# A change to a kernel

A Trainium2 kernel in raw Bass. Each change is traced through the code before it is run; then its result is given, and at the end why.

## The inputs

From the reference program:

~~~python
D_MODEL = 1024
BATCH = 1
SEQ = 128
DEPTH = 2
DEC_BATCH = 1
DEC_SEQ = 256
PAST_LEN = 128
GRID_W = 64
HEAD_DIM = 64
DIFF_HEADS = 4
GQA_HEADS = 8
GQA_KV_HEADS = 2
GQA_GROUP = GQA_HEADS // GQA_KV_HEADS
DIFF_WIDTH = DIFF_HEADS * 2 * HEAD_DIM
GQA_WIDTH = GQA_HEADS * HEAD_DIM
KV_WIDTH = GQA_KV_HEADS * HEAD_DIM
MIX_WIDTH = DIFF_WIDTH + GQA_WIDTH
IN_COLS = 3 * DIFF_WIDTH + GQA_WIDTH + 2 * KV_WIDTH
IN_SPLITS = (DIFF_WIDTH, 2 * DIFF_WIDTH, 3 * DIFF_WIDTH,
             3 * DIFF_WIDTH + GQA_WIDTH, 3 * DIFF_WIDTH + GQA_WIDTH + KV_WIDTH)
D_FF = 2816
N_EXPERTS = 8
TOP_K = 2
N_DENSE = (DEPTH + 1) // 2
N_MOE = DEPTH // 2
Q_BLOCK = 128
ROPE_THETA = 10000.0
EPS = 1e-6
DEEPNORM_ALPHA = (2 * DEPTH) ** 0.25
DEEPNORM_BETA = (8 * DEPTH) ** -0.25
kernel_name = "hybrid_diffusion_diffattn_gqa_moe_step"
~~~

The reference program's inputs, by name, type and shape:

~~~text
x_prompt: float32 [1, 128, 1024]
x_sample: float32 [1, 256, 1024]
cache_a_k: float32 [1, 2, 128, 4, 2, 64]
cache_a_v: float32 [1, 2, 128, 4, 128]
cache_b_k: float32 [1, 2, 128, 2, 64]
cache_b_v: float32 [1, 2, 128, 2, 64]
c: float32 [1, 1024]
c_ctx: float32 [1024]
w_ada: float32 [2, 1024, 6144]
b_ada: float32 [2, 6144]
w_in: float32 [2, 1024, 2304]
w_out: float32 [2, 1024, 1024]
diff_lambda: float32 [2, 4, 64]
diff_subln: float32 [2, 128]
qk_norm_gain: float32 [2, 2, 64]
ln_gain: float32 [2, 2, 1024]
ln_bias: float32 [2, 2, 1024]
w_ffn_gate: float32 [1, 1024, 2816]
w_ffn_up: float32 [1, 1024, 2816]
w_ffn_down: float32 [1, 2816, 1024]
w_router: float32 [1, 1024, 8]
w_moe_gate: float32 [1, 8, 1024, 2816]
w_moe_up: float32 [1, 8, 1024, 2816]
w_moe_down: float32 [1, 8, 2816, 1024]
~~~

## The kernel

This version passes the check below. Parts that the changes do not touch are left out, as marked.

~~~python
import math
from contextlib import ExitStack
import numpy as np
import concourse.bass as bass
from concourse import mybir
F32 = mybir.dt.float32
F32R = mybir.dt.float32r
I32 = mybir.dt.int32
ALU = mybir.AluOpType
ACT = mybir.ActivationFunctionType
AX = mybir.AxisListType.X
P = 128
D = 1024
KD = D // P
DEPTH = 2
NT = 3
# ... lines 17 to 24 left out
FC = 256
# ... lines 26 to 31 left out
TOKENS = NT * P
# ... lines 33 to 42 left out
C_ID, C_UP, C_ONES = 0, 128, 256
# ... lines 44 to 47 left out
C_IOTA = 984
SLOTS = 992
HALF_SLOTS = SLOTS // 2
C_PART = C_IOTA + HALF_SLOTS
# ... lines 52 to 54 left out
C_END = C_ORDER + 3 * 8
SLOTS_PADDED = 1152
FS = 512
NSUPER = 6
HALVES = 33
AHEAD = 16
GRANULES = 33
GU_GRANULES = 22
D_GRANULES = 10
LOADS = 4
# ... lines 65 to 69 left out
T_KIND, T_BASE, T_REST, T_PART, T_ROW, T_EVEN, T_ODD = [TABLE * k for k in range(7)]
ROWS_MAX = 1248
STORES = 48
WIDEST = 320
HI_SLOTS = 7
SUBS = 66
RAWS = 7
RESTS = 22
# ... lines 78 to 84 stand in the diff
    if tail:
        out.append((tail, P * groups, 2 * groups, 0))
    if partner:
        out.append((partner, WIDEST, 2 * groups + (tail > 0), 1))
    return out
def steps_of(blocks, paired):
    out = []
    for n, (at, sc, role) in enumerate(supers_of(paired)):
# ... lines 93 to 95 left out
        halves = [[(n, at, sc, b, h) for b in full] for h in range(2 if sc < NSUPER - 1 else 1)]
        small = [(n, at, sc, b, 0) for b in small]
# ... lines 98 to 100 left out
def is_split(ng):
    return ng in (1, 2)
def subs_of(steps, blocks):
    out, place = [], {}
    last = {step[0:1] + step[4:5]: k for k, step in enumerate(steps) if blocks[step[3]][0] == 0}
    for k in range(1, len(steps) + 1):
        new = []
        for kind, m, count in (("gu", k, 4), ("d", k - 1, 2)):
            if 0 < m < len(steps):
                n, at, sc, b, h = steps[m]
                if blocks[b][0] == 0 and (kind, n, h) not in place:
                    new.append(((last[n, h] + (kind == "d"), kind == "d"), kind, count, n, at, sc, h))
        for _, kind, count, n, at, sc, h in sorted(new):
            place[kind, n, h] = len(out)
            out += [(kind, k, n, at, sc, h, j) for j in range(count)]
# ... lines 116 to 126 left out
def part_view(parts, sub):
    kind, _, _, at, sc, h, j = sub
    if kind == "d":
        pos, r = d_granule(at, sc, 2 * h + j)
    elif sc < NSUPER - 1:
        return parts[(at + j) % GRANULES][2].rearrange("p (q f) -> p q f", q=4)[:, :, FC * h:FC * h + FC]
    else:
        pos, r = at + j // 2, j % 2
    return parts[pos % GRANULES][r].rearrange("p (q f) -> p q f", q=4)
def half_view(buffers, pos, r):
    at = (2 * (pos % GRANULES) + r) % HALVES
    return buffers[:, D * at:D * at + D]
def whole_view(buffers, pos):
    at = 2 * (pos % GRANULES) % HALVES
    return buffers[:, D * at:D * at + 2 * D]
def sub_view(buffers, sub):
    kind, _, _, at, sc, h, j = sub
    if kind == "d":
        pos, r = d_granule(at, sc, 2 * h + j)
        return pos, half_view(buffers, pos, r).rearrange("p (q f) -> p q f", q=4)
    if sc < NSUPER - 1:
        pos = at + j
        return pos, whole_view(buffers, pos).rearrange("p (q f) -> p q f", q=4)[:, :, FC * h:FC * h + FC]
    pos = at + j // 2
# ... lines 151 to 154 left out
def gu_granule(at, sc, kc):
    return (at + kc // 2, kc % 2) if sc < NSUPER - 1 else (at + kc // 4, kc % 4)
# ... lines 157 to 159 left out
    sc, q = divmod(pos, 6)
    kind = "gu" if q < (4 if sc < NSUPER - 1 else 2) else "d"
# ... lines 162 to 165 left out
def tail_tokens(tail):
    return {0: 0, 1: 32, 2: 64}[tail]
# ... lines 168 to 188 left out
    pos = np.arange(2 * P)
# ... lines 190 to 215 left out
def build(nc, x_prompt, x_sample, cache_a_k, cache_a_v, cache_b_k, cache_b_v, c, c_ctx, w_ada,
# ... lines 217 to 220 left out
    with ctx:
# ... lines 222 to 227 left out
        def sem(name):
            return ctx.enter_context(nc.semaphore(name))
# ... lines 230 to 237 left out
        ring = sb_pieces(["ring"], [HALVES * D], F32, False)[0]
# ... lines 239 to 249 left out
        cst, cst_parts = sb_two("cst", [P, C_END])
        x = sb("x", [P, NT, D])
        hT, hT_parts = sb_two("hT", [P, KD, TOKENS])
# ... lines 253 to 292 left out
        where = sb("where", [P, NT, 2])
# ... lines 294 to 296 left out
        base = sb("base", [P, NE])
# ... lines 298 to 318 left out
        proj_in_hi = scratch_parts[:, 5632:8704].rearrange("p (k t) -> p k t", k=KD)
        pT = scratch[:, 7168:8704].rearrange("p (s c k) -> p s c k", s=2, c=2)
        hid_e = cst[:, C_IOTA:C_IOTA + 512].rearrange("p (s f) -> p s f", s=2)
        hidT_e = cst[:, C_COS:C_COS + 512].rearrange("p (s f) -> p s f", s=2)
# ... lines 323 to 327 left out
        o_flat = o[:, :, :].rearrange("p i d -> p (i d)")
        ffn_in_hi = o_parts[:, :, :].rearrange("p i d -> p (i d)").rearrange("p (k t) -> p k t", k=KD)
        ln_par = o_flat[:, 0:2 * D].rearrange("p (a d) -> p a d", a=2)
        mixed = o_flat[:, 2 * D:3 * D]
        early_rows = small[:, 0:D]
        hT_hi = o_parts[:, :, :].rearrange("p i d -> p (i d)")[:, 0:2 * D].rearrange("p (k t) -> p k t", k=KD)
# ... lines 334 to 337 left out
        ln_par_end = [half_view(ring, 17, 0), half_view(ring, 17, 1)]
        mixed_end = hT[:, :, :].rearrange("p k t -> p (k t)")[:, 0:D]
        turned = small[:, 0:4 * NE * NE].rearrange("p (n a e) -> p n a e", n=4, a=NE)
        compared = small[:, 4 * NE * NE:6 * NE * NE].rearrange("p (n a e) -> p n a e", n=2, a=NE)
        in_turn = small[:, 6 * NE * NE:7 * NE * NE].rearrange("p (a e) -> p a e", a=NE)
        before = small[:, 7 * NE * NE:8 * NE * NE].rearrange("p (a e) -> p a e", a=NE)
        rope_a = o_flat[:, 0:512]
        rope_b = o_flat[:, 512:1024]
# ... lines 346 to 351 stand in the diff
        h_table = nc.dram_tensor("h_table", (SLOTS_PADDED, D), F32, kind="Internal").ap()
        x_kept = nc.dram_tensor("x_kept", (P, NT * D), F32, kind="Internal").ap()
        y_rows = nc.dram_tensor("y_rows", (ROWS_MAX + 4 * P, D), F32, kind="Internal").ap()
        ps = ctx.enter_context(nc.psum_tensor("ps", [P, 8, 512], F32))
        ident = cst[:, C_ID:C_ID + P]
# ... lines 357 to 372 left out
        xT_mm = sem("xT_mm")
# ... lines 374 to 395 left out
        gu_mm = sem("gu_mm")
# ... lines 397 to 414 left out
        chosen_ready = sem("chosen_ready")
        prefix_mm = sem("prefix_mm")
        sched_ready = sem("sched_ready")
# ... lines 418 to 423 stand in the diff
        x_back = sem("x_back")
        rows_landed = sem("rows_landed")
        base_turned = sem("base_turned")
        base_act = sem("base_act")
        base_dve = sem("base_dve")
# ... lines 429 to 431 left out
        ring_landed = [sem(f"ring_landed{k}") for k in range(GRANULES)]
        gu_freed = sem("gu_freed")
# ... lines 434 to 445 left out
        rows_cleared = sem("rows_cleared")
# ... lines 447 to 455 left out
        def ada_piece(l, j):
            src = w_ada[l].rearrange("(p k) n -> p k n", k=KD)[:, :, 512 * j:512 * j + 512]
# ... lines 458 to 501 left out
        def ffn_part(q):
            ch, part = divmod(q, 3)
# ... lines 504 to 512 left out
        def expert_loop(eng, at_top, run):
# ... lines 514 to 520 left out
            with nc.body(f"{name}_top", valid_engines=on):
                t = nc.snap(count, min_val=0, max_val=NE - 1)
                variant = eng.value_load(sched[0:1, bass.ds(t + T_KIND, 1)], min_val=0, max_val=last)
                def hint(lo, hi):
# ... lines 525 to 528 left out
                    with eng.If(variant < mid + 1):
                        hint(lo, mid)
                    with eng.If(variant > mid):
                        hint(mid + 1, hi)
                hint(0, last)
                at_top(t, variant)
                tested = list(range(len(SINGLES), last + 1)) + list(range(len(SINGLES)))
                for k in tested[:-1]:
                    eng.br_eq(variant, k, on_true=f"{name}_size{k}", on_false=f"{name}_not{k}").branch_hint(ahead[k])
                    nc.switch_bb(f"{name}_not{k}")
                eng.br(f"{name}_size{tested[-1]}").branch_hint(ahead[tested[-1]])
            for k, (ng, tail, partner) in enumerate(VARIANTS):
                with nc.body(f"{name}_size{k}", valid_engines=on):
                    back = eng.mark_branch_hint_location()
                    top = NE - 2 if partner else NE - 1
                    run(nc.snap(count, min_val=0, max_val=top), ng, tail, partner)
# ... lines 545 to 551 left out
        def _(sp):
# ... lines 553 to 556 left out
            for k, ((kind, src, w), release) in enumerate(gu_plan):
# ... lines 558 to 565 left out
                else:
                    load_chunk(slot, w_ffn_gate[0], w_ffn_up[0], src)
                    for ch in ([] if src == 0 else [src - 1] if src < NCH - 1 else [src - 1, src]):
                        if ch == 0:
                            sp.wait_ge(out_mm, 6)
                        if ch >= D_SLOTS:
                            sp.wait_ge(chunk_done, ch - D_SLOTS + 1)
                        sp.dma_start(down_view(ch % D_SLOTS), down_src(w_ffn_down[0], ch)).then_inc(
# ... lines 574 to 580 stand in the diff
                    for a, src in enumerate((w_moe_gate[0, e], w_moe_up[0, e])):
                        sp.dma_start(whole_view(ring, pos).rearrange("p (k a f) -> p k a f", k=nk, a=2)[:, :, a, :],
                                     src.rearrange("(k p) f -> p k f", p=P)[:, nk * q:nk * q + nk, FS * sc:FS * sc + w]
                                     ).then_inc(landed, 16)
                else:
                    for f in range(2):
                        r0 = FS * sc + FC * q + P * f
                        sp.dma_start(half_view(ring, pos, f), w_moe_down[0, e][r0:r0 + P, :]).then_inc(landed, 16)
            def freed(t, pos):
                kind, _, _, k = granule_of(pos)
                if kind == "gu":
                    sp.wait_ge(gu_freed, t * GU_GRANULES + (k + 1))
                elif pos == GRANULES - 1:
# ... lines 594 to 596 left out
            def experts_of(t):
                return [sp.value_load(sched[0:1, bass.ds(t + at, 1)], min_val=0, max_val=NE - 1)
                        for at in (T_EVEN, T_ODD)]
# ... lines 600 to 608 left out
            with nc.Fori(0, NE - 1, engines=[sp.engine], hint_back_edge=True) as t:
                now = experts_of(t)
                for pos in range(AHEAD, GRANULES):
# ... lines 612 to 614 left out
                for pos in range(AHEAD):
                    freed(t, pos + GRANULES - AHEAD)
                    load_granule(then, pos)
            now = experts_of(NE - 1)
            for pos in range(AHEAD, GRANULES):
# ... lines 620 to 627 left out
        def _(pool):
# ... lines 629 to 653 left out
            pool.dma_start(cond_raw[:, 0, :], c_ctx.rearrange("(p k) -> p k", k=KD)).then_inc(cond_loaded, 16)
            pool.dma_start(cond_raw[:, 1, :], c[0].rearrange("(p k) -> p k", k=KD)).then_inc(cond_loaded, 16)
            pool.wait_ge(pads_cleared, 2)
            pool.dma_start(bada[0:12, :], b_ada[0].rearrange("(j n) -> j n", n=512)).then_inc(bada_loaded, 16)
            pool.dma_start(cst[:, :], consts).then_inc(first_loaded, 16)
# ... lines 659 to 661 left out
            for l in range(DEPTH):
# ... lines 663 to 667 left out
                pool.wait_ge(qkv_copied, 15 * l + 15)
                pool.dma_start(new_a_k[0, l].rearrange("t h c d -> t (h c d)"), qkv[:, 0, AK:AV]).then_inc(stored, 16)
                pool.dma_start(new_a_v[0, l].rearrange("t h d -> t (h d)"), qkv[:, 0, AV:BQ]).then_inc(stored, 16)
# ... lines 671 to 686 stand in the diff
                pool.wait_ge(x_ready, 6 * l + 3)
                if l == 0:
                    pool.wait_ge(ada_mm, 12)
                    pool.dma_start(bada[0:12, :], b_ada[1].rearrange("(j n) -> j n", n=512)).then_inc(bada_loaded, 16)
# ... lines 691 to 696 stand in the diff
            pool.wait_ge(slots_ready, 1)
            for i, n in ((2, 4), (0, 6), (1, 6)):
                pool.wait_ge(hTok_copied, n)
                for a in range(2):
                    pool.indirect_dma_start(h_table[:, :], bass.IndirectOffsetOnAxis(ap=slot_at[:, i, a:a + 1], axis=0),
                                            h_rows[:, i, :], None).then_inc(rows_scattered, 16)
# ... lines 703 to 707 left out
            for i in range(NT):
                if i:
                    pool.wait_ge(folded, 2 * i)
                pool.indirect_dma_start(early_rows, None, y_rows[0:ROWS_MAX, :],
                                        bass.IndirectOffsetOnAxis(ap=row_at[:, 0, i:i + 1], axis=0)
                                        ).then_inc(early_landed[i], 16)
            pool.wait_ge(gu_freed, (NE - 1) * GU_GRANULES + granule_of(18)[3] + 1)
# ... lines 715 to 717 left out
            for i in range(NT):
                pool.indirect_dma_start(late_rows[:, i, :], None, y_rows[0:ROWS_MAX, :],
                                        bass.IndirectOffsetOnAxis(ap=row_at[:, 1, i:i + 1], axis=0)
# ... lines 721 to 734 left out
        def _(act):
# ... lines 736 to 760 left out
            def split_ffn_weight(q):
                ch, part = divmod(q, 3)
                value, _, hi = ffn_part(q)
                if part < 2:
                    k = dense_gu + ch
                    act.wait_ge(gu_landed[gu_slot[k]], gu_value[k])
                    if ch >= 2:
                        act.wait_ge(gu_mm, NT * (ch - 1))
# ... lines 769 to 773 left out
            def copy_columns(j):
                act.wait_ge(ada_expanded, 16 + j + 1)
                act.activation(mod[:, j // 2, 4 * (j % 2):4 * (j % 2) + 4, :],
                               ps[:, piece_bank(1, j), 0:8].rearrange("p (k a) -> p k a", a=2), ACT.Identity,
                               bias=cst[:, C_ONES:C_ONES + 1] if j >= 2 else 0.0).then_inc(ada_exp_copied, 1)
            def modulate_tile(l, i):
# ... lines 780 to 789 left out
                act.activation(hi[:, :, P * i:P * i + P], hT[:, :, P * i:P * i + P], ACT.Copy).then_inc(input_hi, 1)
            def modulate(l, which):
                h = l
                hi = None if which else proj_in_hi
                for kc in range(KD):
                    if kc % 2:
                        if hi is not None:
                            act.wait_ge(hT_dve, 4 * h + kc // 2 + 1)
                            act.activation(hi[:, kc, :], hT[:, kc, :], ACT.Copy).then_inc(input_hi, 1)
                        continue
                    act.wait_ge(xT_mm, 8 * h + kc + 1)
# ... lines 801 to 807 left out
                    if hi is not None:
                        act.wait_ge(hT_act, 4 * h + kc // 2 + 1)
                        act.activation(hi[:, kc, :], hT[:, kc, :], ACT.Copy).then_inc(input_hi, 1)
# ... lines 811 to 865 left out
            def silu(s, k, w):
                act.wait_ge(gu_mm, s + 1)
# ... lines 868 to 939 left out
            for n, k in enumerate(HALF_ORDER):
                act.wait_ge(hTok_mm, n + 1)
                act.activation(h_rows[:, k // 2, 512 * (k % 2):512 * (k % 2) + 512], ps[:, 1 + k, :],
                               ACT.Copy).then_inc(hTok_copied, 1)
# ... lines 944 to 964 stand in the diff
            def expert(t, ng, tail, partner):
                turns = 2 if partner else 1
                s0 = t * STEPS + DENSE
                blocks = blocks_of(ng, tail, partner)
# ... lines 969 to 972 left out
                def silu_step(k):
                    _, _, sc, b, _ = steps[k]
                    rows, f = step_shape(sc, blocks[b][0])
                    act.wait_ge(gu_mm, s0 + (k + 1))
# ... lines 977 to 985 left out
                in_parts = split_steps(steps, blocks) if is_split(ng) else []
                subs = subs_of(steps, blocks)[0] if is_split(ng) else []
                seen = set()
                def split_high(i):
                    pos, raw = sub_view(ring, subs[i])
                    if pos not in seen:
                        seen.add(pos)
                        act.wait_ge(ring_landed[pos % GRANULES], t * 32 + 32 * (pos // GRANULES + 1))
# ... lines 994 to 1003 left out
                if turns > (ng > 0):
                    act.wait_ge(sched_ready, 1).then_inc(hT_hi_ready, turns - (ng > 0))
                for i in subs_before(1):
                    split_high(i)
                for k in range(1 if ng else 0, len(steps) + 1):
                    if k:
                        copy_turned(k - 1)
                    if k < len(steps):
                        ahead = subs_before(k + 1)
                        early = ahead[:2] if len(ahead) > 2 else []
                        for i in early:
                            split_high(i)
                        silu_step(k)
                        if k == 2 and partner:
                            act.wait_ge(rest_turned, t + 1)
                            act.wait_ge(rest_turned, t + 1).then_inc(rows_landed, 16 * LOADS)
                            next_rows(t + turns)
                        elif k == 2:
                            with act.If(t < NE - 1):
                                act.wait_ge(rest_turned, t + 1)
                                next_rows(t + turns)
                        for i in ahead[len(early):]:
                            split_high(i)
                if partner:
                    act.wait_ge(base_turned, t + 2).then_inc(base_act, 1)
                    base_columns(t + turns + 1)
                else:
                    with act.If(t < NE - 1):
                        base_columns(t + turns + 1)
                if partner:
                    act.wait_ge(rest_turned, t + 2).then_inc(rest_act, 1)
                if ng == 0:
                    act.wait_ge(rest_turned, t + 1).then_inc(rest_act, 1)
                rows = [act.value_load(sched[0:1, bass.ds(t + (T_ROW + role), 1)], min_val=0, max_val=ROWS_MAX)
# ... lines 1038 to 1055 left out
                for b, (kind, _, _, role) in enumerate(blocks):
                    tall = {0: P, 1: 32, 2: 64}[kind]
                    row = rows[role] + (0 if role else P * b)
                    act.dma_start(y_rows[bass.ds(row, tall), :], y_sb[0:tall, b, :]).then_inc(rows_out, 16)
# ... lines 1060 to 1062 left out
            def first_silu(t, variant):
                with act.If(variant > 1):
                    act.wait_ge(rest_turned, t + 1)
                    for q in range(2):
                        ins = act.activation(hT[:, 0:4, P + P * q:2 * P + P * q],
                                             ps[:, 2 * q, :].rearrange("p (k t) -> p k t", k=4), ACT.Copy)
                    ins.then_inc(rest_act, 1)
                    act.wait_ge(base_act, t + 1)
                    act.wait_ge(base_dve, t + 1)
                    act.wait_ge(rest_act, t + 1)
                    act.wait_ge(rest_dve, t + 1)
                    act.activation(hT_hi, hT[:, :, 0:2 * P], ACT.Copy).then_inc(hT_hi_ready, 1)
                    act.wait_ge(gu_mm, t * STEPS + (DENSE + 1))
# ... lines 1076 to 1082 left out
        def _(dve):
            chain = [0]
            n_rstd = [0]
            def link(ins):
                chain[0] += 1
                ins.then_inc(dve_step, 1)
                dve.wait_ge(dve_step, chain[0])
# ... lines 1090 to 1115 left out
            def tile_rest(l, i):
                part = (slice(None), slice(None), slice(P * i, P * i + P))
                input_rest(hT_parts[part], hT[part], (proj_in_hi if l else ffn_in_hi)[part])
            def modulate(l, which):
# ... lines 1120 to 1122 left out
                for kc in range(1, KD, 2):
                    dve.wait_ge(xT_mm, 8 * h + kc + 1)
# ... lines 1125 to 1190 left out
            def combine(l, v):
# ... lines 1192 to 1196 left out
                if pr < 4:
# ... lines 1198 to 1201 left out
                    p1, p0 = prob[:, v % 2, 1, 0:nk], prob[:, v % 2, 0, 0:nk]
# ... lines 1203 to 1287 left out
            for l in range(DEPTH):
# ... lines 1289 to 1332 left out
                for i in range(NT):
                    for hf in range(2):
                        part = (slice(None), slice(4 * hf, 4 * hf + 4), slice(P * i, P * i + P))
# ... lines 1336 to 1368 left out
            dve.tensor_tensor(expo[:, :, :], logit[:, :, :], top[:, :].unsqueeze(2).broadcast_to([P, NT, NE]),
# ... lines 1370 to 1372 left out
            for i in range(NT):
                other = logit[:, i, :].unsqueeze(1).broadcast_to([P, NE, NE])
                own = logit[:, i, :].unsqueeze(2).broadcast_to([P, NE, NE])
                dve.tensor_tensor(pr3[:, i], other, own, ALU.is_gt)
                ins = dve.tensor_tensor(pr4[:, i], other, own, ALU.is_equal)
            link(ins)
            low = cst[:, C_LOW:C_LOW + 64]
            link(dve.tensor_tensor(pair2[:, :].rearrange("p (i q) -> p i q", i=NT),
                                   pair2[:, :].rearrange("p (i q) -> p i q", i=NT),
                                   low.unsqueeze(1).broadcast_to([P, NT, 64]), ALU.mult))
# ... lines 1383 to 1391 left out
            link(dve.tensor_tensor(gates[:, :, :], gates[:, :, :], gsum[:, :].unsqueeze(2).broadcast_to([P, NT, NE]),
                                   ALU.mult))
            def base_columns(n):
                dve.wait_ge(base_turned, n)
                dve.tensor_copy(hT[:, 4:8, 0:P], ps[:, 7, :].rearrange("p (k t) -> p k t", k=4)).then_inc(base_dve, 1)
            dve.wait_ge(prefix_mm, 1)
            levels = pairs[:, 0, 0:88].rearrange("p (e n) -> p e n", e=NE)
            link(dve.tensor_tensor(levels, ps[:, 0, 64:64 + NE].unsqueeze(2).broadcast_to([P, NE, 11]),
                                   cst[:, C_LEVEL:C_LEVEL + 11].unsqueeze(1).broadcast_to([P, NE, 11]), ALU.is_gt))
# ... lines 1401 to 1403 left out
            link(dve.tensor_tensor(low3, size[:, :].unsqueeze(1).broadcast_to([P, NE, NE]),
                                   low.rearrange("p (e f) -> p e f", e=NE), ALU.mult))
            link(dve.tensor_reduce(base[:, :], low3, AX, ALU.add))
            link(dve.tensor_scalar(base[:, :], base[:, :], 32.0, None, ALU.mult))
            link(dve.scalar_tensor_tensor(out=slot_of[:, :, :], in0=ps[:, 0, 32:32 + NT * NE].rearrange("p (i e) -> p i e", i=NT),
                                          scalar=1.0, in1=base[:, :].unsqueeze(1).broadcast_to([P, NT, NE]),
                                          op0=ALU.add, op1=ALU.add))
            link(dve.tensor_tensor(slot_of[:, :, :], slot_of[:, :, :], chosen[:, :, :], ALU.mult))
            dve.tensor_reduce(where[:, :, 0:1].rearrange("p i a -> p (i a)"), slot_of[:, :, :], AX, ALU.add)
            link(dve.tensor_reduce(where[:, :, 1:2].rearrange("p i a -> p (i a)"), slot_of[:, :, :], AX, ALU.max))
# ... lines 1414 to 1419 stand in the diff
            link(dve.tensor_scalar(groups[:, :], size[:, :], 2.5, None, ALU.is_gt))
            for g in range(2, 4):
                link(dve.scalar_tensor_tensor(out=groups[:, :], in0=size[:, :], scalar=4 * g - 1.5, in1=groups[:, :],
# ... lines 1423 to 1431 left out
            dve.tensor_copy(stacked[:, 0, :], base[:, :])
# ... lines 1433 to 1441 left out
            link(dve.tensor_tensor(compared, wanted[:, :, :].unsqueeze(2).broadcast_to([P, 2, NE, NE]),
                                   low.rearrange("p (e f) -> p e f", e=NE).unsqueeze(1).broadcast_to([P, 2, NE, NE]),
# ... lines 1444 to 1448 left out
            rest, rest_turn = alone[:, 0, :], alone[:, 1, :]
            link(dve.tensor_tensor(rest, some, large, ALU.subtract))
            dve.tensor_scalar(counted[:, 3:4], counted[:, 2:3], 2.0, 1.0, ALU.mult, ALU.add)
            link(dve.tensor_tensor(rest, rest, little, ALU.subtract))
            dve.tensor_scalar(ahead_of[:, :, :], ahead_of[:, :, :], 2.0, 1.0, ALU.mult, ALU.add)
            link(dve.tensor_tensor(in_turn, rest.unsqueeze(1).broadcast_to([P, NE, NE]),
# ... lines 1455 to 1458 left out
            link(dve.scalar_tensor_tensor(out=rest_turn, in0=rest_turn, scalar=counted[:, 3:4], in1=rest, op0=ALU.add,
# ... lines 1460 to 1462 left out
            dve.tensor_tensor(in_turn, rest_turn.unsqueeze(1).broadcast_to([P, NE, NE]),
                              order_of.unsqueeze(2).broadcast_to([P, NE, NE]), ALU.is_equal)
            link(dve.tensor_tensor(before, rest_turn.unsqueeze(1).broadcast_to([P, NE, NE]),
                                   rest_turn.unsqueeze(2).broadcast_to([P, NE, NE]), ALU.is_lt))
# ... lines 1467 to 1519 left out
            def expert(t, ng, tail, partner):
# ... lines 1521 to 1529 left out
                def split_low(i):
# ... lines 1531 to 1533 left out
                    if (kind, n) not in waited:
                        waited.add((kind, n))
                        if kind == "gu" and n in raw_gate_up:
                            dve.wait_ge(gu_mm, s0 + (raw_gate_up[n] + 1))
# ... lines 1538 to 1551 left out
                if subs:
                    dve.wait_ge(hT_hi_ready, t + 1)
                    dve.wait_ge(gu_mm, s0 + 1)
# ... lines 1555 to 1583 left out
                if partner:
                    dve.wait_ge(base_turned, t + 2).then_inc(base_dve, 1)
# ... lines 1586 to 1654 left out
        def _(pe):
# ... lines 1656 to 1701 left out
            def turn_x(l, which):
# ... lines 1703 to 1706 left out
                for kc in range(KD):
# ... lines 1708 to 1711 left out
                    ins.then_inc(xT_mm, 1)
# ... lines 1713 to 1718 left out
                if routed:
                    logits(KD - 1).then_inc(logit_mm, 1)
# ... lines 1721 to 1817 left out
            def gate_up(s, half):
# ... lines 1819 to 1827 left out
                if half:
                    ins.then_inc(gu_mm, 1)
# ... lines 1830 to 1953 left out
            def turn_back(k):
                i, hf = divmod(k, 2)
                for m in range(4):
                    ins = pe.transpose(ps[:, 1 + k, P * m:P * m + P], hT[:, 4 * hf + m, P * i:P * i + P], ident)
# ... lines 1958 to 1961 left out
            for i in range(NT):
                for b in range(i):
                    pe.matmul(ps[:, 0, 32 + NE * i:32 + NE * i + NE], cst[:, C_ONES:C_ONES + P], chosen[:, b, :],
                              start=(b == 0), stop=False)
                pe.matmul(ps[:, 0, 32 + NE * i:32 + NE * i + NE], cst[:, C_UP:C_UP + P], chosen[:, i, :],
                          start=(i == 0), stop=True)
            for i in range(NT):
                ins = pe.matmul(ps[:, 0, 64:64 + NE], cst[:, C_ONES:C_ONES + P], chosen[:, i, :],
# ... lines 1970 to 1972 left out
                turn_back(k)
            def turn_rows(i, banks):
                for kc in range(KD):
# ... lines 1976 to 1983 stand in the diff
                s0 = t * STEPS + DENSE
                blocks = blocks_of(ng, tail, partner)
                steps = steps_of(blocks, partner > 0)
                starts, ends = ends_of(steps, blocks)
                seen = set()
                in_parts = split_steps(steps, blocks) if is_split(ng) else []
                subs, sub_at = subs_of(steps, blocks) if is_split(ng) else ([], {})
# ... lines 1991 to 1995 left out
                def high_and_low(i, r):
                    c = slice(512 * r, 512 * r + 512)
                    low = part_view(ring_parts, subs[i])[:, 2 * r:2 * r + 2, :]
                    return hi_slots[i % HI_SLOTS][:, c].rearrange("p (a f) -> p a f", a=2), low
                def last_in_parts(k):
                    return blocks[steps[k][3]][1] == P * (ng - 1)
                def gate_up_in_parts(k, half):
                    n, _, sc, b, h = steps[k]
                    col = blocks[b][1]
                    nk = 2 if sc < NSUPER - 1 else 4
                    bank = ps[:, 6 + k % 2, :].rearrange("p (a f) -> p a f", a=2)
                    for kc in range(4 * half, 4 * half + 4):
# ... lines 2008 to 2016 left out
                        ins = pe.matmul(bank, t_hi, w_lo, start=False, stop=(kc == KD - 1))
                        if ends_super(k) and kc % nk == nk - 1 and kc < KD - 1:
                            ins.then_inc(gu_freed, 1)
                    if half:
                        ins.then_inc(gu_mm, counted_to(k))
                def down_in_parts(k):
# ... lines 2023 to 2026 left out
                    for j in range(2):
# ... lines 2028 to 2031 left out
                        for c in range(2):
# ... lines 2033 to 2036 left out
                            if frees and j == 0 and c == 0:
                                ins.then_inc(gu_freed, 1)
# ... lines 2039 to 2048 left out
                def landed(pos):
                    if pos not in seen:
                        seen.add(pos)
                        pe.wait_ge(ring_landed[pos % GRANULES], t * 32 + 32 * (pos // GRANULES + 1))
# ... lines 2053 to 2060 left out
                def gate_up_of(k, half):
                    _, at, sc, b, h = steps[k]
# ... lines 2063 to 2068 left out
                    for kc in range(4 * half, 4 * half + 4):
                        pos, r = gu_granule(at, sc, kc)
                        landed(pos)
                        wt = half_view(ring, pos, 2 * r // nk).rearrange("p (k a f) -> p k a f", k=nk // 2, a=2)[:, r % (nk // 2), :, :]
# ... lines 2073 to 2090 left out
                        if frees_first and kc == 0:
                            first.then_inc(gu_freed, 1)
                        if last_user and r == nk - 1 and not sp_:
                            ins.then_inc(gu_freed, 1)
                    if half:
                        ins.then_inc(gu_mm, counted_to(k))
# ... lines 2097 to 2103 left out
                def down_of(k):
                    n_super, at, sc, b, h = steps[k]
# ... lines 2106 to 2110 left out
                    for f in fs:
                        pos, r = d_granule(at, sc, f)
                        landed(pos)
                        wt = half_view(ring, pos, r)
                        st, sp_ = k in starts and f == fs[0], k in ends and f == fs[-1]
                        if kind == 0:
                            for n in range(2):
                                ins = pe.matmul(ps[:, bank + n, :], hidT_e[:, k % 2, P * (f - fs[0]):P * (f - fs[0]) + P],
                                                wt[:, 512 * n:512 * n + 512], start=st, stop=sp_)
                                if frees and f == fs[0] and n == 0:
                                    ins.then_inc(gu_freed, 1)
                        elif kind == 2:
                            c = P * (f % 2) + 64 * (f // 2) if w == FS else 64 * f
                            for n in range(2):
                                ins = pe.matmul(ps[64 * n:64 * n + 64, bank, :], hidT_e[:, k % 2, c:c + 64],
                                                wt[:, 512 * n:512 * n + 512], start=st, stop=sp_)
                                if frees and f == fs[0] and n == 0:
                                    ins.then_inc(gu_freed, 1)
                        else:
                            for n in range(4):
                                ins = pe.matmul(ps[32 * n:32 * n + 32, bank, 0:256], hidT_e[:, k % 2, 32 * f:32 * f + 32],
                                                wt[:, 256 * n:256 * n + 256], start=st, stop=sp_)
                                if frees and f == fs[0] and n == 0:
                                    ins.then_inc(gu_freed, 1)
                        if r == 1 and sc < NSUPER - 1 and ends_granule(k, f // 2):
                            ins.then_inc(d_freed, 1)
                    if sc == NSUPER - 1 and n_super < len(supers_of(partner > 0)) - 1 and ends_granule(k, 0):
                        ins.then_inc(y_mm, HELD)
                    if in_parts and n_super in raw_downs and blocks[b][3] == 0 and (k or ng > 1):
# ... lines 2140 to 2145 left out
                def turn_next(n):
                    pe.wait_ge(rows_landed, (n + 1) * (16 * LOADS))
                    turn_rows(0, (6, 7)).then_inc(base_turned, 1)
                if ng == 0:
                    pe.wait_ge(base_act, t + 1)
                    pe.wait_ge(base_dve, t + 1)
                    pe.wait_ge(base_dve, t + 1).then_inc(rest_turned, 1)
# ... lines 2153 to 2156 left out
                for k in range(len(steps) + 1):
                    if k == 1:
                        if ng:
                            pe.wait_ge(rest_act, t + 1)
# ... lines 2161 to 2167 stand in the diff
                        gate_up_in_parts(k, 0)
                    elif k < len(steps):
                        gate_up_of(k, 0)
# ... lines 2171 to 2176 left out
                    if k:
# ... lines 2178 to 2180 left out
                        if k == len(steps):
# ... lines 2182 to 2184 left out
                            if partner:
                                pe.wait_ge(hidT_copied, s0 + turns * STEPS).then_inc(base_turned, 1)
                                pe.wait_ge(hidT_copied, s0 + turns * STEPS).then_inc(rest_turned, 1)
                                turn_next(t + turns)
                            else:
                                with pe.If(t < NE - 1):
                                    turn_next(t + turns)
                        if k - 1 in in_parts:
# ... lines 2193 to 2202 stand in the diff
                    pe.wait_ge(base_dve, t + 1)
                    for kc in range(KD):
                        pos, r = gu_granule(0, 0, kc)
                        if r == 0:
                            pe.wait_ge(ring_landed[pos], t * 32 + 32)
                        wt = half_view(ring, pos, r).rearrange("p (a f) -> p a f", a=2)
# ... lines 2209 to 2214 stand in the diff
_INS = ["x_prompt", "x_sample", "cache_a_k", "cache_a_v", "cache_b_k", "cache_b_v", "c", "c_ctx", "w_ada",
        "b_ada", "w_in", "w_out", "diff_lambda", "diff_subln", "qk_norm_gain", "ln_gain", "ln_bias",
        "w_ffn_gate", "w_ffn_up", "w_ffn_down", "w_router", "w_moe_gate", "w_moe_up", "w_moe_down"]
# ... lines 2218 to 2228 left out
        args.append(nc.dram_tensor(name, a.shape, mybir.dt.from_np(a.dtype), kind="ExternalInput").ap())
# ... lines 2230 to 2234 left out
~~~

## The check

Each version is built for the chip and then run in the instruction-level simulator with its race detector on. The run must end, and the outputs must be finite and agree with the reference within bounds. A version can fail by a data race, a semaphore race, a deadlock, NaN or inf, wrong values, a read of memory that it has not written, or a refusal by the build. The simulator fills memory that was never written with NaN and refuses most reads of bytes that still belong to an earlier tile.

## Change 1, to the kernel above

~~~diff
--- before.py
+++ after.py
@@ -78,7 +78,7 @@
 def supers_of(paired):
     if not paired:
         return [(6 * sc, sc, 0) for sc in range(NSUPER)]
-    return [(GRANULES * turn + 6 * sc, sc, (turn + sc) % 2 if sc < NSUPER - 1 else turn)
+    return [(GRANULES * turn + 6 * sc, sc, (turn + sc) % 2)
             for turn in range(2) for sc in range(NSUPER)]
 def blocks_of(groups, tail, partner):
     out = [(0, P * g, 2 * g, 0) for g in range(groups)]
@@ -346,6 +346,7 @@
         ffn_w_hi = [qkv_flat_parts[:, 0:6144], scratch_parts[:, 0:6144]]
         hi_slots = ([o_parts[:, 2, :], ada_rows_parts[:, :], squares_parts[:, :]]
                     + [qkv_flat_parts[:, 4096 + D * j:4096 + D * j + D] for j in range(4)])
+        first_pick = o_flat[:, 0:NT * P].rearrange("p (i t) -> p i t", i=NT)
         h_rows = qkv_flat[:, 4096:4096 + NT * D].rearrange("p (i d) -> p i d", i=NT)
         y_sb = qkv_flat[:, 4096:4096 + HELD * D].rearrange("p (b d) -> p b d", b=HELD)
         late_rows = y_sb
@@ -418,6 +419,7 @@
         hTok_mm = sem("hTok_mm")
         hTok_copied = sem("hTok_copied")
         slots_ready = sem("slots_ready")
+        pick_ready = sem("pick_ready")
         table_cleared = sem("table_cleared")
         rows_scattered = sem("rows_scattered")
         x_stored = sem("x_stored")
@@ -574,7 +576,7 @@
                             d_landed[ch % D_SLOTS], 16)
             def load_granule(experts, pos):
                 kind, sc, q, _ = granule_of(pos)
-                e = experts[sc % 2 if sc < NSUPER - 1 else 0]
+                e = experts[sc % 2]
                 landed = ring_landed[pos]
                 if kind == "gu":
                     nk, w = (2, FS) if sc < NSUPER - 1 else (4, FC)
@@ -671,16 +673,6 @@
                 pool.dma_start(new_b_k[0, l].rearrange("t h d -> t (h d)"), qkv[:, 0, BK:BV]).then_inc(stored, 16)
                 pool.dma_start(new_b_v[0, l].rearrange("t h d -> t (h d)"), qkv[:, 0, BV:COLS]).then_inc(stored, 16)
                 rstds(3, 4)
-                if l == 1:
-                    for r0 in range(0, SLOTS_PADDED, P):
-                        pool.dma_start(h_table[r0:r0 + P, :].rearrange("r (c f) -> r c f", f=P),
-                                       cst[:, C_ONES:C_ONES + P].unsqueeze(1).broadcast_to([P, KD, P])
-                                       ).then_inc(table_cleared, 16)
-                    for r0 in range(0, ROWS_MAX, P):
-                        tall = min(P, ROWS_MAX - r0)
-                        pool.dma_start(y_rows[r0:r0 + tall, :].rearrange("r (c f) -> r c f", f=P),
-                                       cst[0:tall, C_ONES:C_ONES + P].unsqueeze(1).broadcast_to([tall, KD, P])
-                                       ).then_inc(rows_cleared, 16)
                 pool.wait_ge(oT_mm, 6 * l + 6)
                 load_ln(l, 0)
                 rstds(3, 1)
@@ -691,6 +683,15 @@
                     pool.wait_ge(ada_expanded, 16)
                     load_ln(0, 1)
                     load_params(1)
+                    for r0 in range(0, SLOTS_PADDED, P):
+                        pool.dma_start(h_table[r0:r0 + P, :].rearrange("r (c f) -> r c f", f=P),
+                                       cst[:, C_ONES:C_ONES + P].unsqueeze(1).broadcast_to([P, KD, P])
+                                       ).then_inc(table_cleared, 16)
+                    for r0 in range(0, ROWS_MAX, P):
+                        tall = min(P, ROWS_MAX - r0)
+                        pool.dma_start(y_rows[r0:r0 + tall, :].rearrange("r (c f) -> r c f", f=P),
+                                       cst[0:tall, C_ONES:C_ONES + P].unsqueeze(1).broadcast_to([tall, KD, P])
+                                       ).then_inc(rows_cleared, 16)
                     rstds(3, 1)
             pool.dma_start(x_kept, x[:, :, :].rearrange("p i d -> p (i d)")).then_inc(x_stored, 16)
             pool.wait_ge(table_cleared, 16 * (SLOTS_PADDED // P))
@@ -944,21 +945,25 @@
                 if n == 1:
                     act.wait_ge(top_ready, 1)
                     act.activation(expo[:, :, :], expo[:, :, :], ACT.Exp).then_inc(expo_ready, 1)
-            def load_rows(at):
-                for where_at, tall, p0, i in zip(at, (P, P, 64, 64), (0, 0, 0, 64), (0, 1, 2, 2)):
-                    act.dma_start(x[p0:p0 + tall, i, :], h_table[where_at, :]).then_inc(rows_landed, 16)
+            def load_row_block(at, tall, p0, i):
+                act.dma_start(x[p0:p0 + tall, i, :], h_table[at, :]).then_inc(rows_landed, 16)
             def next_rows(t):
                 base, rest, part = [act.value_load(sched[0:1, bass.ds(t + at, 1)], min_val=0, max_val=SLOTS_PADDED - w)
                                     for at, w in ((T_BASE, P), (T_REST, WIDEST - P), (T_PART, TOKENS - WIDEST))]
-                load_rows([bass.ds(base, P), bass.ds(rest, P), bass.ds(rest + P, 64), bass.ds(part, 64)])
+                load_row_block(bass.ds(base, P), P, 0, 0)
+                load_row_block(bass.ds(rest, P), P, 0, 1)
+                load_row_block(bass.ds(rest + P, 64), 64, 0, 2)
+                load_row_block(bass.ds(part, 64), 64, 64, 2)
             def base_columns(n):
                 act.wait_ge(base_turned, n)
                 act.activation(hT[:, 0:4, 0:P], ps[:, 6, :].rearrange("p (k t) -> p k t", k=4), ACT.Copy).then_inc(base_act, 1)
+            base_columns(1)
             act.wait_ge(rows_scattered, 16 * 2 * NT)
             act.wait_ge(x_stored, 16)
-            act.wait_ge(xT_mm, 16)
-            load_rows([slice(0, P), slice(P, 2 * P), slice(2 * P, WIDEST), slice(WIDEST, TOKENS)])
-            base_columns(1)
+            act.wait_ge(xT_mm, 16).then_inc(rows_landed, 16)
+            load_row_block(slice(P, 2 * P), P, 0, 1)
+            load_row_block(slice(2 * P, TOKENS), P, 0, 2)
+            act.wait_ge(xT_mm, 16).then_inc(rows_landed, 16)
             act.wait_ge(rows_cleared, 16 * -(-ROWS_MAX // P))
             act.wait_ge(sched_ready, 1).then_inc(rows_out, STORES)
             act.wait_ge(sched_ready, 1).then_inc(y_act, HELD)
@@ -1414,6 +1419,14 @@
             link(dve.tensor_tensor(where[:, :, 0:1], where[:, :, 0:1], where[:, :, 1:2], ALU.subtract))
             link(dve.tensor_scalar(where[:, :, 0:2], where[:, :, 0:2], -1.0, None, ALU.add))
             dve.tensor_copy(slot_at[:, :, :], where[:, :, 0:2]).then_inc(slots_ready, 1)
+            iota = cst[:, C_IOTA:C_IOTA + P]
+            for i in range(NT):
+                ins = dve.tensor_scalar(first_pick[:, i, :], iota, where[:, i, 0:1], None, ALU.is_equal)
+            link(ins)
+            for i in range(NT):
+                ins = dve.scalar_tensor_tensor(out=first_pick[:, i, :], in0=iota, scalar=where[:, i, 1:2],
+                                               in1=first_pick[:, i, :], op0=ALU.is_equal, op1=ALU.add)
+            ins.then_inc(pick_ready, 1)
             some = cst[:, C_ORDER:C_ORDER + NE]
             order_of = cst[:, C_ORDER + NE:C_ORDER + 2 * NE]
             odd_turn = cst[:, C_ORDER + 2 * NE:C_ORDER + 3 * NE]
@@ -1976,8 +1989,12 @@
                     ins = pe.transpose(ps[:, banks[kc // 4], P * (kc % 4):P * (kc % 4) + P], x[:, i, P * kc:P * kc + P], ident)
                 return ins
             pe.wait_ge(hTok_copied, 6)
-            pe.wait_ge(rows_landed, 16 * LOADS)
-            turn_rows(0, (6, 7)).then_inc(base_turned, 1)
+            pe.wait_ge(pick_ready, 1)
+            for kc in range(KD):
+                for i in range(NT):
+                    ins = pe.matmul(ps[:, 6 + kc // 4, P * (kc % 4):P * (kc % 4) + P], h_rows[:, i, P * kc:P * kc + P],
+                                    first_pick[:, i, :], start=(i == 0), stop=(i == NT - 1))
+            ins.then_inc(base_turned, 1)
             pe.wait_ge(sched_ready, 1)
             def expert(t, ng, tail, partner):
                 turns = 2 if partner else 1
@@ -2161,7 +2178,7 @@
                             pe.wait_ge(rest_dve, t + 1)
                     if in_parts and k == in_parts[0]:
                         pe.wait_ge(hT_lo_ready, t + 1)
-                    if k == 0 and ng:
+                    if k == 0:
                         seen.update(gu_granule(0, 0, kc)[0] for kc in range(KD))
                         continue
                     if k in in_parts:
@@ -2193,10 +2210,25 @@
                             down_in_parts(k - 1)
                         else:
                             down_of(k - 1)
+            def first_step_small(t, kind):
+                for kc in range(KD):
+                    pos, r = gu_granule(0, 0, kc)
+                    if r == 0:
+                        pe.wait_ge(ring_landed[pos], t * 32 + 32)
+                    wt = half_view(ring, pos, r).rearrange("p (a f) -> p a f", a=2)
+                    tall = tail_tokens(kind)
+                    f = FS * tall // P
+                    for j in range(P // tall):
+                        ins = pe.matmul(ps[tall * j:tall * j + tall, 6, 0:2 * f].rearrange("p (a f) -> p a f", a=2),
+                                        hT[:, kc, 0:tall], wt[:, :, f * j:f * j + f], start=(kc == 0), stop=(kc == KD - 1))
+                    if r == 1 and kc < KD - 1:
+                        ins.then_inc(gu_freed, 1)
+                ins.then_inc(gu_mm, 1)
             def first_step(t, variant):
                 with pe.If(variant > 1):
                     pe.wait_ge(y_act, t * HELD + HELD)
                     pe.wait_ge(y_dve, t * HELD + HELD)
+                    pe.wait_ge(rows_landed, t * (16 * LOADS) + 16 * LOADS)
                     turn_rows(1, (0, 1))
                     turn_rows(2, (2, 3)).then_inc(rest_turned, 1)
                     pe.wait_ge(base_act, t + 1)
@@ -2209,6 +2241,14 @@
                         ins = pe.matmul(ps[:, 6, :].rearrange("p (a f) -> p a f", a=2), hT[:, kc, 0:P], wt[:, :, 0:FC],
                                         start=(kc == 0), stop=(kc == KD - 1))
                     ins.then_inc(gu_mm, 1)
+                with pe.If(variant < 1):
+                    pe.wait_ge(base_act, t + 1)
+                    pe.wait_ge(base_dve, t + 1)
+                    first_step_small(t, 1)
+                with pe.If(variant == 1):
+                    pe.wait_ge(base_act, t + 1)
+                    pe.wait_ge(base_dve, t + 1)
+                    first_step_small(t, 2)
             expert_loop(pe, first_step, expert)
 QT_AFTER = [range(0, 0), range(0, 2), range(2, 5), range(5, 11), range(11, 14)]
 EXPAND_OF = {4: [4, 5], 5: [6, 7], 6: [8], 7: [9], 8: [10], 9: [11], 10: [], 11: []}
~~~

### Trace

1. Hunks in order.
 - `supers_of`: role of the paired last super becomes `(turn + sc) % 2`.
 - `first_pick`: new F32 view of `o_flat[:, 0:384]`.
 - `pick_ready`: new semaphore.
 - `load_granule`: last super takes `experts[sc % 2]`.
 - Pool: clearing of `h_table` and `y_rows` moves from layer 1 to layer 0.
 - ACT: the four-block initial load becomes two DMAs plus two 16-increments of `rows_landed`; `base_columns(1)` comes first.
 - DVE: builds `first_pick` from `cst` and `where`.
 - PE: 24 matmuls of `h_rows` against `first_pick` into banks 6 and 7 replace the transposes.
 - PE `expert`: k == 0 always skipped.
 - PE: new `first_step_small`, called for variants 0 and 1; `rows_landed` wait moved into the variant > 1 branch.

2. Do loads and consumers agree on the last super? For a pair, turn 0 has sc = 5 with role (0+5)%2 = 1, and SP loads `experts[1]`, T_ODD. Turn 1 has role 0, and SP again takes T_ODD of that turn. This is the rule of sc = 1 and 3: role 1 then role 0, always from `experts[1]`. Unpaired turns give role 0. The role-0 total stays at 33 granules: sc 0, 2, 4 (18) and sc 1, 3 (12) plus one last super (3). The first last-super goes through `down_of`, whose printed tail still carries `ins.then_inc(y_mm, HELD)` for `n_super < len - 1`. The step-order, `starts` and split-buffer rules are partly left out, and no printed line keeps the old role.

3. Are the pick values right? `where` becomes slot sum minus maximum and the maximum, each then lowered by 1 and linked: two zero-based slots. `tensor_scalar` sets 1 where iota equals the first; after `link(ins)`, the second op adds the match with the other. The slots differ, so entries are 0 or 1. Each matmul computes `h_rows.T @ pick`: 128 feature rows by 128 slot columns, summed over i = 0, 1, 2, which is the transposed row table for slots 0 to 127. Unused slots become 0 instead of the cleared ones, both finite. The constant contents are left out; the name and width (496 columns) of C_IOTA fit an iota.

4. Who owns those bytes? `iota` lies in `cst` at 984..1111, and `hid_e` shares it, but `hid_e` is the expert hidden buffer and is filled only after gate/up matmuls, which follow `pick_ready` through PE. `first_pick` overlays `ln_par`, `rope_a` and `hT_hi`. The first two belong to layer work whose results feed the routing DVE has computed. `hT_hi` is written by ACT after `base_act` and `base_dve` reach t+1, which follow `base_turned`, put on the last pick matmul. `ln_par_end` lies in `ring`. PE reads after `pe.wait_ge(pick_ready, 1)`, signalled by the last pick op on DVE; the earlier two tiles of that loop precede it on the same engine's FIFO.

5. Is `h_rows` still intact? PE waits `hTok_copied` 6 for all halves. Later overwriting through `y_sb` or `hi_slots` follows the base copies; ACT also waits `rows_scattered` before entering the expert loop, so the scatter reads are finished.

6. PSUM: `turn_back` uses banks 1 to 6, evacuated under `hTok_copied` 6. Banks 6 and 7 receive eight groups in sequence, four per bank in disjoint 128-column ranges. By the Trainium skill's PSUM page a start clears bits and not data, and groups here never interleave, so finished columns survive. ACT reads 6 and DVE reads 7 after `base_turned`.

7. Could ACT or DVE deadlock? ACT's `base_columns(1)` needs PE, which needs `hTok_copied` 6 (issued by ACT earlier) and `pick_ready`. The pick ops follow `slots_ready` directly. The old DVE base copy depended on rows scattered after `slots_ready`, so its call must already stand later than that point. No cycle follows.

8. `rows_landed` adds 16 + 16 + 16 + 16 = 64, matching LOADS = 4. The two DMAs fill x blocks 1 and 2 with slots 128..255 and 256..383, the same placement as before. Block 0 is not read before `next_rows` rewrites it, since the base comes from the picks. ACT still waits `x_stored` and `xT_mm` before touching `x`.

9. Can a later load overtake the initial one? For variant > 1, `pe.wait_ge(rows_landed, t * 64 + 64)` comes before `rest_turned`, and ACT waits `rest_turned` before `next_rows`: ordered. For variant 0 or 1, PE increments `rest_turned` on base waits alone. At t = 1 the previous `turn_next(1)` has waited 128, so old loads are down; a middle t = 4 likewise has 320. At t = 0 nothing printed waits for 64 before `next_rows(1)` writes the same x blocks. That is a write-write race if the first expert has at most 64 tokens. The first expert owns slot 0, and mean load is 768/8 = 96 tokens, so the path depends on the routing data, which is not printed. Three or more 32-token units give ng ≥ 1.

10. `first_step_small`: tall 32 gives f = 128, four column strips of 256 words; tall 64 gives f = 256, two strips of 512 words, within bank 6. `gu_freed` increments at kc = 1, 3, 5, matching `r == nk - 1 and not sp_`; the fourth granule stays with the next step's `frees_first`. `gu_mm` gains 1, which `silu_step(0)` awaits. Bank 6 is free because `base_act` t+1 is awaited. The expert marks positions 0..3 as seen after these waits. The `variant == 1` condition relies on expression equality, which the printed lines do not refute.

11. The moved clears keep 9 and 10 DMAs, so the waits of 144 and 160 hold. They read ones from `cst`; scatter and output stores wait for the totals. Nothing uses the tables earlier.

12. Weighing: the only concrete hazard is step 9's t = 0 small-expert write race, possible only for particular routing. The riskiest access on the ordinary path is the PE read of `first_pick`, closed by `pe.wait_ge(pick_ready, 1)`, with its later overwrite closed by `base_act`/`base_dve`. A first expert near the mean load takes the ordered branch, so the forecast is a pass, with the data race as the main alternative.

Verdict before the run: it passes the check (chance of passing: 71 in 100).

### Result

The version failed with a data race.

~~~text
RaceCondition: Single-core race (core 0)
WRITE(x) without proper synchronization with prior op WRITE(x) that updates rows_landed to 32, but this WRITE only waited on rows_landed >= 0. Both are SDMA packets (numbered per (queue, engine) ring, over the whole run, in the order their producers registered them): prior is packets on HWDGE queue of Activation (qActDynamicHW) engines 0,1,2,3,4,5,6,7,8,9,10,11,12,13,14,15 (#0 on engine 0); current is packets on HWDGE queue of Activation (qActDynamicHW) engines 0,1,2,3,4,5,6,7,8,9,10,11,12,13,14,15 (#3 on engine 0): same ring (engine 0), but no packet from #0 up to (not including) #3 carries D [cut]
Prior Instruction I-2057 : ACT DMACopy out=[dt.float32@x_set+1024:[[3072, 128], [1, 1024]]] in=[dt.float32@h_table_set+131072:[[1024, 128], [1, 1024]]] queue=qActDynamicHW mode=Copy oob_is_err=True cce_op=AluOpType.bypass single_packet=False ant_dge_precooked=True  update:S[rows_landed]+=16
Current Instruction I-2551 : ACT DMACopy out=[dt.float32@x_set+1024:[[3072, 128], [1, 1024]], R64[Activation_bcreg0_lo:Activation_bcreg0_hi]] in=[dt.float32@h_table_set:R[Activation_tmp_2549][[1024, 128], [1, 1024]], R64[Activation_bcreg0_lo:Activation_bcreg0_hi]] queue=qActDynamicHW mode=Copy oob_is_err=True cce_op=AluOpType.bypass single_packet=False ant_dge_precooked=True  update:S[rows_landed]+=16
~~~

## Trying a fix

Step 9 found this. I-2057 (#0, `rows_landed` to 32) fills `x` block 1; I-2551 (#3) rewrites it from `next_rows(1)` with no wait above 0. The message is cut at "carries D". The `ng == 0` release of `rest_turned` can itself be made to follow the old loads.

~~~diff
--- before.py
+++ after.py
@@ -2167,4 +2167,5 @@
                     pe.wait_ge(base_act, t + 1)
                     pe.wait_ge(base_dve, t + 1)
+                    pe.wait_ge(rows_landed, t * (16 * LOADS) + 16 * LOADS)
                     pe.wait_ge(base_dve, t + 1).then_inc(rest_turned, 1)
                 if not in_parts:
~~~

At t = 0 PE now waits for 64, the two initial DMAs plus two plain increments, before `rest_turned`; ACT waits for that before `next_rows(1)`. Later turns ask for a count `turn_next` already reached, and the new loads' increments follow the wait, so neither a deadlock nor a semaphore race should arise. The larger branch already has its wait. The remaining risk is a second fault in left-out step-order or split-buffer lines for the changed last-super role. Chance of passing: 82 in 100.

The patched version passed the check.

The pass confirms that the `ng == 0` path lacked the order; the patched version was not run on a chip. It cures the fault: both initial DMAs must land before PE raises `rest_turned`. It gives up an overlap: at t = 0 a small expert's later PE steps also wait, though only the reload needs it. A wait by ACT under `elif k == 2`, before `next_rows(t + turns)`, should serve too by the printed waits.

## Why change 1 failed

The Trainium skill's DMA page gives the rule: one queue does not order the writes of two DMAs; the first one's full completion count, waited for before the second is issued, does. Before the change, `pe.wait_ge(rows_landed, 16 * LOADS)` ahead of `base_turned` gave that order to every variant.

On a chip, late old rows could replace the new ones, since `turn_next` counts arrivals only.

The trace in hindsight. Step 9 found the exact pair: "At t = 0 nothing printed waits for 64 before `next_rows(1)` writes the same x blocks." Step 9 rightly left the path to the routing data. The error is in how step 12 weighed it: it took the mean load of 96 tokens that step 9 names as a reason for the ordered branch. A mean says nothing about the first scheduled expert, and the routing was never checked.

The printed code keeps the small path reachable. The change adds `with pe.If(variant < 1)` and `first_step_small(t, 1)` for every t, including 0. The former wait of 64 was unconditional; its replacement sits only inside `with pe.If(variant > 1)`. The t = 0 small path was an open race for any routing that takes it.

Step 9's later counts, 128 at t = 1 and 320 at t = 4, are right, and the patched version showed no second fault in the check.

To carry over. When an unconditional wait moves into one variant's branch, trace every other variant, its first trip included, up to the next access that the wait had ordered; here that was a DMA write of the same buffer. Do not discount an unordered path by an average load.
